# A change to a kernel

A Trainium2 kernel in raw Bass. Each change is traced through the code before it is run; then its result is given, and at the end why.

## The inputs

From the reference program:

~~~python
D_MODEL = 2048
BATCH = 1
SEQ = 256
DEPTH = 1
PLE_DIM = 256
MIX_WIDTH = D_MODEL
HG_KEY = 128
HG_VAL = 128
HG_WIDTH = MIX_WIDTH // 2
HG_HEADS = HG_WIDTH // HG_KEY
ATT_HEAD_DIM = 128
ATT_WIDTH = MIX_WIDTH - HG_WIDTH
ATT_HEADS = ATT_WIDTH // ATT_HEAD_DIM
DILATED_BRANCHES = ((128, 1), (512, 4), (2048, 16))
ATT_BLOCK = 128
CHUNK = 64
D_FF = 5632
CONV_WIDTH = 3
EPS = 1e-6
IN_SIZES = (HG_WIDTH, HG_WIDTH, HG_WIDTH, HG_WIDTH, ATT_WIDTH, ATT_WIDTH, ATT_WIDTH)
IN_COLS = sum(IN_SIZES)
Q_BLOCK = 128
MIX_WIDTH_2 = D_MODEL
DIFF_HEADS = 4
DIFF_QK_DIM = 128
DIFF_V_DIM = 2 * DIFF_QK_DIM
DIFF_WIDTH = DIFF_HEADS * DIFF_V_DIM
GMLP_CHUNK = 128
GMLP_GROUPS = 8
GMLP_GROUP_DIM = 128
GMLP_WIDTH = GMLP_GROUPS * GMLP_GROUP_DIM
IN_DIM = 3 * DIFF_HEADS * 2 * DIFF_QK_DIM // 2 * 2 // 2 * 1 + 0
IN_DIM = 2 * (DIFF_HEADS * 2 * DIFF_QK_DIM) + DIFF_WIDTH + 2 * GMLP_WIDTH
NUM_BUCKETS = 32
MAX_DISTANCE = 128
FFN_HIDDEN = ((8 * D_MODEL // 3 + 255) // 256) * 256
def setup_inputs(seed=0):
    out = dict(first_inputs(seed))
    for name, value in second_inputs(seed + 1).items():
        if name != "x":
            out[name + "_2"] = value
    return out
def setup_inputs(seed=0):
    import zlib
    import numpy as np
    out = dict(_drawn_inputs(seed))
    spreads = {}
    factors = {'conv_b': 2.922,
     'ffn_norm_g_2': 2.906,
     'lambda_q1_2': 5.532,
     'lambda_k2_2': 64.0,
     'subln_g_2': 3.622,
     'gmlp_ln_g_2': 5.632,
     'gmlp_ln_b_2': 23.254,
     'gmlp_b_2': 4.703}
    for name, (base, spread) in spreads.items():
        noise = np.random.default_rng([zlib.crc32(name.encode()), seed]).standard_normal(out[name].shape)
        drawn = base * np.exp(spread * noise) if base else spread * noise
        out[name] = __import__('jax').numpy.asarray(drawn.astype(out[name].dtype))
    for name, factor in factors.items():
        out[name] = (out[name] * factor).astype(out[name].dtype)
    return out
~~~

## The kernel

This version passes the check below. Parts that the changes do not touch are left out, as marked.

~~~python
import itertools
from contextlib import ExitStack
import concourse.bass as bass
import numpy as np
from concourse import mybir
ALU = mybir.AluOpType
ACT = mybir.ActivationFunctionType
AX = mybir.AxisListType
F32 = mybir.dt.float32
F32R = mybir.dt.float32r
U32 = mybir.dt.uint32
P = 128
S = 256
D = 2048
KT = D // P
# ... lines 16 to 18 left out
HH = 8
# ... lines 20 to 22 left out
OUT_ORDER = (2, 3, 0, 1)
# ... lines 24 to 48 left out
RAW = 4
# ... lines 50 to 64 left out
def stream_plan():
    plan, chunk, group, used = {}, 0, 0, [0] * RAW
    last = [None] * RAW
    for name, iters, body, per in PHASES:
# ... lines 69 to 76 left out
        plan[name] = dict(iters=iters, body=body, per=per, chunk=chunk, group=group,
                          used=list(used), uses=uses, back=back)
        chunk += iters * body
        group += 2 * IN1_ROWS if name == "in1" else 6 if name == "in2" else iters * 2 if name in COLUMN_PHASES else 0
        used = [u + iters * n for u, n in zip(used, uses)]
    return plan
def two_blocks_program(nc: bass.Bass, t: dict, out: bass.AP):
    plan = stream_plan()
    ctx = ExitStack()
    with ctx:
# ... lines 87 to 89 left out
        def sem(name):
            if name not in sems:
                sems[name] = ctx.enter_context(nc.semaphore(name))
            return sems[name]
# ... lines 94 to 104 left out
        ident = sb("ident", [P, P])
# ... lines 106 to 109 left out
        with nc.sbuf_tensor("ff", [P, 16, S], F32) as ff:
            pass
        ff_place = sb("ff_place", [P, 12, S])
        p_x = sb("p_x", [P, 2, 2 * S], F32R)
        ff_sum = [ff[:, 4 * i:4 * i + 4, :] for i in range(2)]
        ff_out = [ff[:, 4 * i + 8:4 * i + 12, :] for i in range(2)]
        eps = sb("eps", [P, 1])
        stat = sb("stat", [P, 64])
        lam = sb("lam", [P, 8])
        tok = sb("tok", [P, 90])
        lb = sb("lb", [P, 4 * HH])
# ... lines 121 to 126 stand in the diff
        col = {}
        at = 0
        for rows in ROW_TILES:
# ... lines 130 to 136 left out
        def xw(a, n):
            return xa_work[:, a:a + n]
        def ffw(a, n):
            return ff[:, :, :].rearrange("p k t -> p (k t)")[:, a:a + n]
        def tiles(ap):
            return ap.rearrange("p (k t) -> p k t", t=S)
# ... lines 143 to 159 left out
        hg_k = ffw(0, 2048)
# ... lines 161 to 166 left out
        y_rows = {"out1": gw(14336, 4096).rearrange("p (a c) -> p a c", a=2),
                  "down1": xw(4096, 4096).rearrange("p (a c) -> p a c", a=2)}
        final_rows = gw(14336, 4096).rearrange("p (a c) -> p a c", a=2)
        gain_row = {"out1": gw(12288, 2048), "down1": ffw(0, 2048), "out": gw(12288, 2048)}
        square_out = {"out1": gw(4096, 1024), "down1": ffw(2048, 1024), "up": gw(5120, 1024), "in2": gw(8192, 1024),
                      "glu": gw(10240, 1024), "out": gw(10240, 1024)}
        glu_gate, glu_rows = [ap.rearrange("p (a c) -> p a c", a=2) for ap in (ffw(2048, 1024), ffw(0, 1024))]
        block_turned, staged = ffw(3072, 1024), ffw(1024, 1024)
        query_rows, query_turned = ffw(2048, 1024).rearrange("p (a c) -> p a c", a=2), ffw(3072, 1024)
        h_turned = {"in2": xw(4096, 1024), "glu": gw(14336, 1024), "pg2": xw(6144, 1024)}
        h_staged = {"in2": xw(5120, 1024), "glu": gw(15360, 1024), "pg2": xw(7168, 1024)}
# ... lines 178 to 180 left out
        sigmoids = {"pg1": [ffw(0, 1024), ffw(1024, 1024)], "pg2": [gw(8192, 1024), gw(9216, 1024)]}
        pe_out = {"pe1": gw(8192, 4096), "pe2": gw(10240, 4096)}
        pe_back = {"pe1": xw(0, 4096), "pe2": ffw(0, 4096)}
# ... lines 184 to 190 left out
        def block_columns(turned, a):
            return turned.rearrange("p (j a k r) -> p a k j r", j=4, a=2, r=32)[:, a]
        def staged_half(blocks, a):
            return blocks.rearrange("p (i a k r) -> p a k i r", i=4, a=2, r=32)[:, a]
# ... lines 195 to 200 left out
        def in_blocks(ap):
            return ap.rearrange("p k (i r) -> p k i r", r=32)
        def turn_bank(q):
            return 4 + 2 * (q % 2)
        bias = gw(10240, 1024).rearrange("p (h k) -> p h k", h=4)
# ... lines 206 to 212 stand in the diff
        ln_rows = [ffw(2048, 1024), ffw(3072, 1024)]
        in2_tok = gw(4096, 2048).rearrange("p (a h e) -> p a h e", a=2, h=4)
        vn_tok = gw(8192, 2048).rearrange("p (a n c) -> p a n c", a=2, c=P)
        spatial_out = gw(6144, 2048)
        factor_u = [xw(4608 + 1024 * n, 1024) for n in range(2)]
        diff_rows = ffw(0, 2048)
        lam_in = gw(5376, 512)
        p0 = gw(8192, 1024).rearrange("p (n k) -> p n k", n=8)
        p1 = ffw(2048, 2048).rearrange("p (n k) -> p n k", n=8)
        pt_att = gw(9216, 3072)
        av_tok = gw(12288, 2048).rearrange("p (n e) -> p n e", e=P)
        d0 = xw(0, 1024).rearrange("p (n k) -> p n k", n=8)
        d1 = xw(1024, 2048).rearrange("p (n k) -> p n k", n=8)
        def row_source(name):
            src = t["conv_w"][0, int(name[-1])] if name[:-1] == "conv_w" else \
                t[name] if name == "final_norm_g_2" else t[name][0]
            return src.rearrange("(n c) -> n c", c=P)
        g_high = g[:, FT - KT:FT, :]
        FACTORS = {"in1": ("ln_mix_pre", xa), "out1": (None, g), "up": ("ln_ffn_pre", xa), "pg1": (None, g),
# ... lines 232 to 235 left out
        def chunk_no(ph, i, j):
            return plan[ph]["chunk"] + i * plan[ph]["body"] + j
        def iterations(eng, ph, body, peel=0, unroll=False, tail=0):
            n = plan[ph]["iters"]
            if unroll or n - peel - tail < 2:
# ... lines 241 to 249 left out
        def steps(by_iteration):
            return lambda i: by_iteration[i]() if isinstance(i, int) and i in by_iteration else None
        def positions(by_chunk):
            return {j: steps({c // 8: f for c, f in by_chunk.items() if c % 8 == j}) for j in range(8)}
# ... lines 254 to 256 left out
        def _(sp):
            def weight(w, k0, nk, c0, n):
                return w.rearrange("(k p) n -> p k n", p=P)[:, k0:k0 + nk, bass.ds(c0, n)]
            def load(ph, i, j, src, peeled=True):
# ... lines 261 to 268 left out
                sp.dma_start(raw[s][:, :].rearrange("p (k n) -> p k n", k=k), src).then_inc(sem(f"raw_landed{s}"), 16)
            def columns(ph, mats, width, kts=KT, at=None, order=None, peel=0, column=None, after=None):
                def body(i):
                    for j in range(plan[ph]["body"]):
                        if at and j in at:
                            at[j](i)
                        if ph == "in1" and isinstance(i, int) and i == 0 and j < RAW:
                            continue
                        gr, q = divmod(j, kts // 4)
                        w = mats[gr]
                        if order:
                            q = order[q]
                        load(ph, i, j, weight(w[0], 4 * q, 4, (column(i) if column else i * width) + w[1], 512), peel > 0)
                    if after:
                        after(i)
                iterations(sp, ph, body, peel=peel, unroll=order is not None)
# ... lines 285 to 313 left out
            def block_column(dram, j):
                return bass.AP(dram.tensor, dram.offset + 256 * j, [[1024, 32], [32 * 1024, 4], [1, 256]])
            def block_rows(ap, j):
                return ap[32 * j:32 * (j + 1), :].rearrange("p (i m) -> p i m", i=4)
# ... lines 318 to 325 left out
            def take_queries(n):
                def take(i):
                    if i == 3 + n // 2:
# ... lines 329 to 331 left out
                        for j in range(4):
                            sp.dma_start(block_rows(query_blocks[n], j), block_column(up_turned_dram, j)).then_inc(sem("blocks_loaded"), 16)
# ... lines 334 to 336 left out
            columns("in1", [(t["w_in"][0], 0), (t["w_in"][0], 512)], 1024, peel=7,
                    at={1: both(put_queries(0), put_queries(2)), 2: both(take_queries(0), take_queries(2)),
                        5: both(put_queries(1), put_queries(3)), 6: both(take_queries(1), take_queries(3))},
                    column=lambda i: 1024 * IN1_ORDER[i], after=lambda i: store_bias() if i == 0 else None)
            def load_row(name, src):
                sp.dma_start(gain_row[name], src.broadcast_to([P, D])).then_inc(sem("gain_row_landed"), 16)
            def load_down_row(i):
                sp.wait_ge(sem("up_low"), plan["up"]["iters"])
                load_row("down1", t["ln_ffn_post"])
            def load_final_row(i):
# ... lines 347 to 357 stand in the diff
                sp.dma_start(embeds_dram[no - 1], pe_out[ph]).then_inc(sem("pe_stored"), 16)
            def take_back(ph):
                no = int(ph[-1])
                sp.wait_ge(sem("pe_stored"), 16 * no)
                sp.dma_start(pe_back[ph], embeds_dram[no - 1]).then_inc(sem("pe_loaded"), 16)
            def take_first(i):
                sp.wait_ge(sem("chunks_multiplied"), plan["down1"]["chunk"])
                take_back("pe1")
            def take_second(i):
                sp.wait_ge(sem("glu_low"), plan["glu"]["iters"])
# ... lines 368 to 371 left out
            def take_blocks(n):
                sp.wait_ge(sem("blocks_stored"), n * 16 + 16 * BEFORE_GLU)
                for j in range(4):
                    sp.dma_start(block_rows(staged, j), block_column(turned_dram, j)).then_inc(sem("blocks_loaded"), 16)
# ... lines 376 to 378 left out
            def take_up_blocks(i, gr):
                sp.wait_ge(sem("blocks_stored"), i * 32 + (16 * gr + 16 + 16 * IN1_TURNS))
                for j in range(4):
                    sp.dma_start(block_rows(up_staged, j), block_column(up_turned_dram, j)).then_inc(sem("blocks_loaded"), 16)
# ... lines 383 to 390 left out
            def take_h(i):
                sp.wait_ge(sem("up_summed1"), plan["up"]["iters"])
# ... lines 393 to 401 left out
            def take_h_blocks(ph, q):
                sp.wait_ge(sem("blocks_stored"), 16 * (h_block_no(ph, q) + 1))
                if q:
                    sp.wait_ge(sem("factor_ready"), FACTOR[ph] + q)
                for j in range(4):
                    sp.dma_start(block_rows(h_staged[ph], j), block_column(up_turned_dram, j)).then_inc(sem("blocks_loaded"), 16)
# ... lines 408 to 416 stand in the diff
                        5: earlier(lambda i: put_up_blocks(i - 1, 1)), 6: put_h},
                    after=lambda i: put_away("pe1") if isinstance(i, int) and i == 0 else None)
            w = t["w_down"][0]
# ... lines 420 to 426 stand in the diff
                    peel=1,
                    at={2: at_step(1, lambda: put_h_blocks("in2", 0)), 3: at_step(1, lambda: take_h_blocks("in2", 0)),
# ... lines 429 to 431 left out
            for hd in range(4):
                skew = bass.AP(bias_dram.tensor, bias_dram.offset + hd * 512, [[1, P], [1, S]])
# ... lines 434 to 440 left out
            columns("in2", [(t["w_in_2"][0], 0), (t["w_in_2"][0], 512)], 1024, peel=5,
                    column=lambda i: 1024 * IN2_ORDER[i])
            columns("out2", [(t["w_out_2"][0], 0), (t["w_out_2"][0], 512)], 1024, peel=2,
                    at={1: at_step(1, lambda: put_h_blocks("glu", 0)), 2: at_step(1, lambda: take_h_blocks("glu", 0)),
                        5: at_step(1, lambda: put_h_blocks("glu", 1)), 6: at_step(1, lambda: take_h_blocks("glu", 1))})
            columns("glu", [(t["ffn_w1_2"][0], 0), (t["ffn_w3_2"][0], 0)], 512, peel=2,
                    at={6: earlier(put_blocks), 7: earlier(take_blocks)})
            w = t["ffn_w2_2"][0]
            columns("down2", [(w, 0), (w, 512)], 1024, kts=FT,
                    at={6: lambda i: put_blocks(plan["glu"]["iters"]), 7: lambda i: take_blocks(plan["glu"]["iters"]),
                        8: take_second,
                        16: lambda i: put_h_blocks("pg2", 0), 17: lambda i: take_h_blocks("pg2", 0)})
            columns("down2b", [(w, 1024), (w, 1536)], 1024, kts=FT,
                    at={5: lambda i: put_h_blocks("pg2", 1), 6: lambda i: take_h_blocks("pg2", 1),
                        16: lambda i: put_h_blocks("pg2", 2), 17: lambda i: take_h_blocks("pg2", 2)})
            columns("pg2", [(t["pl_w_gate_2"][0], 0), (t["pl_w_gate_2"][0], 512)], 1024, at={6: load_final_row}, peel=2)
# ... lines 457 to 461 left out
        def bank(n, k=1):
            return ps[:, n:n + k, :].rearrange("p b c -> p (b c)")
# ... lines 464 to 480 left out
        def _(pool):
# ... lines 482 to 520 left out
            def up_products(i):
# ... lines 522 to 526 left out
                pool.tensor_tensor(g[:, bass.ds(i * 4, 4), S:2 * S], ff_sum[1][:, :, :],
                                   g[:, bass.ds(i * 4, 4), 0:S].bitcast(F32), ALU.subtract).then_inc(sem("up_low"), 1)
# ... lines 529 to 550 left out
        def _(act):
            A = nc.scalar.activation
            def high(ph, i, j):
# ... lines 554 to 561 left out
                A(w_hi[j % SPLIT][:, :], raw[s][:, :], ACT.Copy).then_inc(sem("w_hi_ready"), 1)
            def root_table(cell=63):
# ... lines 564 to 585 left out
            def turned_high(ph, q):
                gain, x = FACTORS[ph]
                act.wait_ge(sem("turned"), TURNED[ph] + q + 1)
                src = bank(turn_bank(q), 2)
# ... lines 590 to 604 left out
            def high_part(x, q, src):
                A(x[:, 4 * q:4 * q + 4, 0:S], src, ACT.Copy).then_inc(sem("factor_high"), 1)
            def first(f):
                return lambda i: f() if isinstance(i, int) and i == 0 else None
            def stream(ph, at=None, peel=0, unroll=False, tail=0, started=False, late=False):
                at = at or {}
                last = ph == NPH[-1]
                final = (plan[ph]["iters"] - 1, plan[ph]["body"] - 1)
                def body(i):
                    for j in range(plan[ph]["body"]):
                        if not (last and i == plan[ph]["iters"] - 1 and j + SPLIT >= plan[ph]["body"]) \
                                and not (late and (i, j) == final) and not (started and isinstance(i, int) and i == 0 and j == 0):
                            high(ph, i, j + SPLIT)
                        if j in at:
                            at[j](i)
                iterations(act, ph, body, peel=peel, unroll=last or unroll, tail=tail)
# ... lines 621 to 628 left out
            A(stat[:, 12:13], eps[:, 0:1], ACT.Copy).then_inc(sem("table_loaded"), 1)
# ... lines 630 to 635 left out
            def x_square(a):
                for landed in ("x_first_landed", "x_landed0", "x_landed1", "x_landed2"):
                    act.wait_ge(sem(landed), 32)
                A(ffw(a * D, D), x_in[:, a * D:(a + 1) * D], ACT.Square, accum_out=tok[:, a:a + 1]).then_inc(sem("x_squared"), 1)
# ... lines 640 to 646 left out
            A(w_hi[0][:, 0:1024], raw[0][:, 0:1024], ACT.Copy).then_inc(sem("first_half_high"), 1)
# ... lines 648 to 650 left out
            A(w_hi[0][:, 1024:2048], raw[0][:, 1024:2048], ACT.Copy).then_inc(sem("w_hi_ready"), 1)
# ... lines 652 to 663 left out
            def gate_sigmoid():
                act.wait_ge(sem("banks_read"), 2)
                A(z[:, 2048:4096], z[:, 2048:4096], ACT.Sigmoid).then_inc(sem("f_sigmoid"), 1)
            def query_silu():
                act.wait_ge(sem("banks_read"), 4)
# ... lines 669 to 693 left out
            def probabilities(rows_, c):
                act.wait_ge(sem("att_inverse"), 1)
                for n in range(8):
                    A(rows_[:, n, :], rows_[:, n, :], ACT.Copy, scale=stat[:, c + n:c + n + 1]).then_inc(sem("att_probs"), 1)
            def turned_probabilities(n, at, b):
                act.wait_ge(sem("att_transposed"), n)
                A(pt_att[:, at:at + 1024], bank(b, 2), ACT.Copy).then_inc(sem("att_probs_copied"), 1)
# ... lines 701 to 713 left out
            def hgrn_high(q):
                act.wait_ge(sem("hg_turned"), q + 1)
                for k in range(4):
                    last = A(g[:, 4 * q + k, 0:S], bank(4 + 2 * q, 2)[:, k * S:(k + 1) * S], ACT.Copy,
                             scale=c_of("hgrn_norm", 4 * q + k, 1))
                last.then_inc(sem("factor_high"), 1)
            stream("in1", unroll=True, at=positions({
# ... lines 721 to 735 left out
                35: lambda: rows(4, 12288, 0, ACT.Copy),
                slot(7) + 1: lambda: decay(7),
                39: lambda: rows(5, 12288, 1, ACT.Copy),
                40: lambda: exponentials(1, p1),
                42: lambda: exponentials(2, p0),
                43: lambda: rows(6, 4096, 0, ACT.Copy),
# ... lines 742 to 744 left out
                47: lambda: rows(7, 4096, 1, ACT.Copy),
# ... lines 746 to 749 left out
                53: head_roots,
                55: lambda: (rows(9, 6144, 1, ACT.Silu), hgrn_high(0))}))
# ... lines 752 to 759 stand in the diff
                    act.wait_ge(sem("embed_half"), 2 * (no - 1) + n // 2 + 1)
                else:
                    act.wait_ge(sem("chunks_multiplied"), chunk_no(ph, 0, n // 2) + 1)
                A(pe_out[ph][:, 1024 * n:1024 * (n + 1)], bank(2 * (n % 2), 2), ACT.Copy).then_inc(sem("pe_read"), 1)
# ... lines 764 to 771 stand in the diff
            high("out1", 1, 9)
            embed_group("pe1", 0)
            embed_group("pe1", 1)
# ... lines 775 to 786 left out
            def up_evacuation(i, gr):
# ... lines 788 to 793 left out
                for a in range(2):
                    last = A(up_rows[:, a, :], bank(2 * gr + a), ACT.Copy, scale=tok[:, NORMS["up"] + 12 + a:NORMS["up"] + 13 + a])
                last.then_inc(sem("up_rows"), 1)
            def up_columns(i, gr):
                act.wait_ge(sem("blocks_loaded"), i * 128 + (64 * gr + 64 + 64 * IN1_TURNS))
                if not (isinstance(i, int) and i == 0):
                    act.wait_ge(*((sem("up_low"), i) if gr else (sem("up_conv0"), i * 8)))
                for a in range(2):
                    last = A(in_blocks(ff_sum[gr][:, :, a * P:(a + 1) * P]), staged_half(up_staged, a), ACT.Copy)
                last.then_inc(sem(f"up_summed{gr}"), 1)
            def affine(ph, gr):
                def f(i):
# ... lines 806 to 808 left out
                    for n in range(4):
                        c = i * 4 + (44 * gr + n)
                        A(ff_out[gr][:, n, :], ff_sum[gr][:, n, :], ACT.Identity,
                          bias=cols[:, bass.ds(c + col["conv_b"], 1)],
                          scale=cols[:, bass.ds(c + col["conv_w2"], 1)]).then_inc(sem(f"{ph}_tap{gr}"), 1)
                return f
            def gelu_gate(i):
                act.wait_ge(sem("up_conv0"), i * 8 + 8)
                A(ff_out[0][:, :, :], ff_out[0][:, :, :], ACT.Gelu_apprx_tanh).then_inc(sem("up_gate_ready"), 1)
# ... lines 818 to 825 left out
            def glu_high(i):
                act.wait_ge(sem("blocks_loaded"), i * 64 + 64 * (BEFORE_GLU + 1))
                for a in range(2):
                    last = A(in_blocks(g[:, bass.ds(i * 4, 4), a * P:(a + 1) * P]), staged_half(staged, a), ACT.Copy)
                last.then_inc(sem("glu_high"), 1)
            def product_high(i):
                act.wait_ge(sem("up_product"), i + 1)
                A(g[:, bass.ds(i * 4, 4), 0:S], ff_sum[1][:, :, :], ACT.Copy).then_inc(sem("up_high"), 1)
# ... lines 834 to 844 left out
            stream("up", {0: lambda i: (first(lambda: token_roots("up"))(i), earlier(affine("up", 0))(i), earlier(product_high_stored, 2)(i)),
# ... lines 846 to 848 left out
            ups = plan["up"]["iters"]
            stream("down1", unroll=True, at={
                0: lambda i: (affine("up", 0)(ups - 1), product_high(ups - 2)),
# ... lines 852 to 858 stand in the diff
                10: lambda i: mixed_square("down1", 2, 0, done("down1b", 0, 10), HALVES["down1b"] + 1),
                20: lambda i: root_table()})
            mixed_square("down1", 3, 1, done("down1b", 0, 21), HALVES["down1b"] + 2)
            token_roots("down1")
# ... lines 863 to 879 left out
            stream("pg1", unroll=True, started=True, late=True, at={
                0: steps({1: lambda: (row_squares("in2", 1), staged_high("in2", 0))}),
                3: lambda i: sigmoid("pg1", 2 * i),
                4: lambda i: (row_squares("in2", 2 * i), steps({1: lambda: staged_high("in2", 1)})(i)),
                5: steps({1: lambda: turned_high("in2", 2)}),
                7: steps({0: lambda: sigmoid("pg1", 1)})})
            sigmoid("pg1", 3)
            high("pg1", 1, 9)
            def masks_turned():
                act.wait_ge(sem("ws_transposed"), 1)
                A(gw(11264, 1024), bank(0, 2), ACT.Copy).then_inc(sem("ws_ready"), 1)
                act.wait_ge(sem("bias_flipped"), 1)
                A(gw(10240, 1024), bank(2, 2), ACT.Copy).then_inc(sem("bias_flipped"), 1)
# ... lines 893 to 898 left out
            def diff_values(gr):
                act.wait_ge(sem("chunks_multiplied"), done("in2", 3, 4 * gr + 3))
                for a in range(2):
                    last = A(gw(4096 + 1024 * a + 512 * gr, 512), bank(2 * gr + a), ACT.Copy,
# ... lines 903 to 916 left out
            def factor_gelu(gr):
                act.wait_ge(sem("banks_read"), plan["in2"]["group"] + 5 + gr)
# ... lines 919 to 922 left out
            def map_copies():
                act.wait_ge(sem("diff_transposed"), 1)
                A(xw(3072, 1536), bank(4, 3), ACT.Copy).then_inc(sem("diff_probs_copied"), 1)
# ... lines 926 to 978 left out
            def last_sigmoid(a):
                A(sigmoids["pg2"][1][:, 512 * a:512 * (a + 1)], bank(2 + a), ACT.Sigmoid).then_inc(sem("last_sigmoid"), 1)
                root_table(60 + a)
# ... lines 982 to 999 left out
            A(o, o, ACT.Copy, scale=tok[:, NORMS["out"] + 13:NORMS["out"] + 14]).then_inc(sem("out_rows"), 1)
# ... lines 1001 to 1003 left out
        def _(pe):
            mm = nc.tensor.matmul
            def turn(ph, q):
# ... lines 1007 to 1012 left out
                for k in range(4):
                    for a in range(2):
                        last = nc.tensor.transpose(bank(turn_bank(q), 2)[:, k * S + a * P:k * S + (a + 1) * P],
                                                   h_rows[:, a, (4 * q + k) * P:(4 * q + k + 1) * P],
                                                   mirror if a and ph == "in1" else ident[:, :])
                last.then_inc(sem("turned"), 1)
            def spread_scale(ph):
                pe.wait_ge(sem("scale_diagonal"), SPREAD[ph])
                for a in range(2):
                    last = mm(bank(7)[:, a * P:(a + 1) * P], ones[:, :], part[:, a * P:(a + 1) * P], start=True, stop=True)
# ... lines 1023 to 1036 stand in the diff
                return mm(ps[:, 4 * gr + n, 0:S], lo[:, k, w], x[:, 0:S], start=False, stop=end)
            def by_narrow_columns(gr, n, k, x, hi, lo, begin, end):
                w = slice(n * P, (n + 1) * P)
# ... lines 1040 to 1055 left out
            def group_free(ph, i, gr):
                first_groups = plan[ph]["group"]
                if ph == "in1":
# ... lines 1059 to 1063 left out
                    elif n:
                        pe.wait_ge(sem("banks_read"), n - 1)
                elif ph == "out1":
# ... lines 1067 to 1074 left out
                elif ph == "down1":
                    pe.wait_ge(sem("up_rows"), plan["up"]["iters"] * 2 + (gr - 1))
# ... lines 1077 to 1093 left out
                elif ph == "out2":
                    pe.wait_ge(sem("banks_read"), first_groups + gr - 1)
                elif ph == "in2" and i == 2:
                    pe.wait_ge(sem("banks_read"), first_groups + 3)
# ... lines 1098 to 1101 left out
                else:
                    pe.wait_ge(sem("banks_read"), first_groups + i * 2 + (gr - 1))
# ... lines 1104 to 1116 left out
            def stream(ph, x, ready=None, order=None, at=None, middle=None, tail=0, peel=0, unroll=False, inside=None):
# ... lines 1118 to 1182 left out
            def embedding(ph, after, turned):
                no = int(ph[-1])
                pe.wait_ge(sem("p_ready"), no)
# ... lines 1186 to 1283 left out
            def turn_probabilities(n):
# ... lines 1285 to 1293 left out
                for k in range(8):
                    src = p0[:, k, :] if n == 2 else p1[:, k, n * P:(n + 1) * P]
# ... lines 1296 to 1307 left out
            def recurrent_rows():
                pe.wait_ge(sem("factor_ready"), FACTOR["out1"] + 2)
# ... lines 1310 to 1317 left out
            def turn_recurrent(q):
                pe.wait_ge(sem("hg_gated"), q + 1)
                for k in range(4):
                    for a in range(2):
                        last = nc.tensor.transpose(bank(4 + 2 * q, 2)[:, k * S + a * P:k * S + (a + 1) * P],
                                                   hg_rows[:, 1024 * a + (4 * q + k) * P:1024 * a + (4 * q + k + 1) * P],
                                                   mirror if a else ident[:, :])
                last.then_inc(sem("hg_turned"), 1)
            stream("in1", xa, ("factor_ready", 0), unroll=True,
# ... lines 1327 to 1336 left out
                slot(6) + 4: lambda: (level(6), attention_scores(1)),
                slot(7) + 4: lambda: (level(7), attention_scores(2)),
                46: lambda: (turn_probabilities(0), turn_probabilities(1)),
# ... lines 1340 to 1350 stand in the diff
                   inside={(0, 2): lambda: turn("pg1", 2), (1, 0): lambda: turn("pg1", 3)},
                   at={6: steps({1: lambda: turn("in2", 2)})})
            G = plan["in2"]["group"]
            def turn_masks():
                pe.wait_ge(sem("banks_read"), G + 1)
                pe.wait_ge(sem("ws_masked"), 1)
                for n in range(8):
                    last = nc.tensor.transpose(bank(0, 2)[:, n * P:(n + 1) * P], ws_in[:, n, :], ident[:, :])
# ... lines 1359 to 1367 left out
            def late_maps():
                pe.wait_ge(sem("banks_read"), G + 4)
# ... lines 1370 to 1374 left out
            def transpose_maps():
                pe.wait_ge(sem("diff_probs"), 1)
                for n in range(12):
                    hd = n % 4
                    src = d0[:, 2 * hd, :] if n < 4 else d1[:, 2 * hd, (n // 4 - 1) * P:(n // 4) * P]
                    last = nc.tensor.transpose(bank(4, 3)[:, n * P:(n + 1) * P], src, ident[:, :])
# ... lines 1381 to 1389 left out
            def diff_attend():
                pe.wait_ge(sem("spatial_copied"), 1)
                pe.wait_ge(sem("rows_read"), 14)
                ptd = xw(3072, 1536).rearrange("p (n q) -> p n q", q=P)
# ... lines 1394 to 1423 left out
        def _(dve):
# ... lines 1425 to 1430 left out
            def low(ph, i, j):
# ... lines 1432 to 1435 left out
                V.tensor_tensor(w_lo[j % SPLIT][:, :], raw[j % RAW][:, :], w_hi[j % SPLIT][:, :].bitcast(F32),
                                ALU.subtract).then_inc(sem("w_lo_ready"), 1)
# ... lines 1438 to 1446 left out
            def scale_diagonal(at, second=None):
                for a in range(2):
                    order = second if a and second is not None else ident[:, :]
# ... lines 1450 to 1462 left out
            def mixed_gains(name, n, gr):
# ... lines 1464 to 1468 left out
                dve.wait_ge(sem("mixed_squared"), 8 * (name == "down1") + 8)
                token_sums(name)
            def mixed_add(name, q):
                dve.wait_ge(sem("mixed_read"), 4 * (name == "down1") + q + 1)
# ... lines 1473 to 1479 left out
            def turned_low(ph, q):
                gain, x = FACTORS[ph]
                src = tiles(bank(turn_bank(q), 2))
# ... lines 1483 to 1514 left out
            def low_part(x, q, src):
                highs[0] += 1
                dve.wait_ge(sem("factor_high"), highs[0])
                V.tensor_tensor(x[:, 4 * q:4 * q + 4, S:2 * S], src, x[:, 4 * q:4 * q + 4, 0:S].bitcast(F32),
                                ALU.subtract).then_inc(sem("factor_ready"), 1)
            def first(f):
                return lambda i: f() if isinstance(i, int) and i == 0 else None
            def stream(ph, evac=None, peel=0, at=None, unroll=False, tail=0, started=False, before=None, early=False):
                pl = plan[ph]
                last = ph == NPH[-1]
                per = pl["per"]
                at = at or {}
                def skipped(i, j):
                    late = {"out1": 1, "down1b": 1}.get(ph, 0)
                    return isinstance(i, int) and (i == pl["iters"] - 1 and j >= pl["body"] - late
                                                   or started and i == 0 and j == 0)
                def begun(i, j):
                    return ph == "in1" and isinstance(i, int) and i == 0 and j < 2
                def body(i):
                    for j in range(pl["body"]):
                        if before and j in before:
                            before[j](i)
                        if early and j % per == per - 1:
                            dve.wait_ge(sem("chunks_multiplied"), chunk_no(ph, i, j) + 1)
                            evac(i, j // per)
                        if not (last and i == pl["iters"] - 1 and j + SPLIT >= pl["body"]):
                            if not skipped(i, j) and not begun(i, j):
                                low(ph, i, j + SPLIT)
                        if j in at:
                            at[j](i)
                        if evac and not early and j % per == per - 1 and not (last and (i, j) == (pl["iters"] - 1, pl["body"] - 1)):
                            dve.wait_ge(sem("chunks_multiplied"), chunk_no(ph, i, j) + 1)
                            evac(i, j // per)
                iterations(dve, ph, body, peel=peel, unroll=last or unroll, tail=tail)
# ... lines 1549 to 1572 left out
            def first_difference(half, ready, done_):
                c = slice(1024 * half, 1024 * (half + 1))
                dve.wait_ge(sem(ready), 1)
                V.tensor_tensor(w_lo[0][:, c], raw[0][:, c], w_hi[0][:, c].bitcast(F32), ALU.subtract).then_inc(sem(done_), 1)
# ... lines 1577 to 1593 left out
            def x_scale():
# ... lines 1595 to 1599 left out
                V.tensor_tensor(lb[:, 0:8], c_of("lb_logits", 0, 8), c_of("lb_logits", 0, 8), ALU.subtract).then_inc(sem("lb_centered"), 1)
# ... lines 1601 to 1614 left out
            def evac_second(i, gr):
# ... lines 1616 to 1618 left out
                src = tiles(bank(2 * gr, 2))
                if i < 2:
                    sum_halves(gr, dst).then_inc(sem("groups_summed"), 1)
                    dve.wait_ge(sem("groups_summed"), 2 * i + gr + 5)
                    src = dst
                V.tensor_tensor(dst, src, over_tiles(scale[:, :], 4), ALU.mult).then_inc(sem("banks_read"), 1)
# ... lines 1625 to 1631 left out
            def evac_first(i, gr, late=False):
                if i in (2, 3):
                    turn_queries(2 * i + gr - 4)
                if i < IN1_ROWS and ((i, gr) != (1, 1) or late):
# ... lines 1636 to 1639 left out
                    src = dst if i < 2 else tiles(bank(2 * gr, 2))
                    V.tensor_tensor(dst, src, over_tiles(scale[:, :], 4), ALU.mult).then_inc(sem("banks_read"), 1)
# ... lines 1642 to 1672 left out
            def relative(l):
# ... lines 1674 to 1696 left out
                if m == CHUNK:
# ... lines 1698 to 1701 left out
                    V.tensor_tensor(mirrored[:, :, 0, :], sums[:, :, 0, CHUNK:CHUNK + 1].broadcast_to([P, HH, CHUNK]),
                                    sums[:, :, 0, 0:CHUNK], ALU.subtract).then_inc(sem("level_rel"), 1)
# ... lines 1704 to 1709 left out
                V.tensor_tensor(block_half(chunks, m, 0), ref, s_late, ALU.subtract).then_inc(sem("level_rel"), 1)
# ... lines 1711 to 1732 left out
            def merge(l):
# ... lines 1734 to 1739 left out
                for a in range(2):
                    mask = level_mask[:, l - 1, a, :].rearrange("p (o b m) -> p o b m", o=1, m=m).broadcast_to([P, HH, 64 // m, m])
                    src = bank(4, 2).rearrange("p (n a b m) -> p n a b m", n=HH, a=2, m=m)[:, :, a, :, :]
# ... lines 1743 to 1783 left out
            def hgrn_low(q):
                gained_low(g, q, bank(4 + 2 * q, 2).rearrange("p (k t) -> p k t", t=S), "hgrn_norm")
            stream("in1", evac_first, unroll=True, at=positions({
# ... lines 1787 to 1824 left out
                50: attention_low,
                53: normed_rows,
                54: lambda: gate_rows(0),
# ... lines 1828 to 1837 stand in the diff
            mixed_add("out1", 1)
            turned_low("up", 0)
            low("pe1", 0, SPLIT)
            turned_low("up", 1)
            mixed_add("out1", 2)
            mixed_add("out1", 3)
# ... lines 1844 to 1858 left out
            def turn_up(i, gr):
# ... lines 1860 to 1864 left out
                for a in range(2):
                    last = V.transpose(block_columns(up_block_turned, a), up_rows[:, a, :].rearrange("p (k j c) -> p k j c", k=4, c=32))
                last.then_inc(sem("blocks_turned"), 1)
            def convolve(i, gr, tap):
                for n in range(4):
                    if tap == 1:
                        dve.wait_ge(sem(f"up_tap{gr}"), i * 4 + (n + 1))
                    else:
                        dve.wait_ge(sem(f"up_conv{gr}"), i * 8 + (n + 1))
                    c = i * 4 + (44 * gr + n + col[f"conv_w{2 - tap}"])
                    V.scalar_tensor_tensor(ff_out[gr][:, n, tap:S], ff_sum[gr][:, n, 0:S - tap], cols[:, bass.ds(c, 1)],
                                           ff_out[gr][:, n, tap:S], ALU.mult, ALU.add).then_inc(sem(f"up_conv{gr}"), 1)
            def earlier_tap(gr, tap):
                return lambda i: None if isinstance(i, int) and i == 0 else convolve(i - 1, gr, tap)
            stream("up", turn_up, peel=1, started=True,
                   at={0: first(lambda: row_sums("up")), 1: lambda i: (first(lambda: norm_scale("up"))(i), earlier_tap(0, 1)(i)),
                       2: earlier_tap(0, 2), 4: earlier_tap(1, 1), 5: earlier_tap(1, 2)})
# ... lines 1882 to 1888 stand in the diff
            low("down1b", 0, 23)
            mixed_add("down1", 1)
            turned_low("pg1", 0)
            low("pe2", 0, SPLIT)
            turned_low("pg1", 1)
            mixed_add("down1", 2)
            mixed_add("down1", 3)
# ... lines 1896 to 1907 left out
            stream("pg1", lambda i, gr: gate("pg1", 2 * i + gr), unroll=True, started=True,
                   at={0: steps({1: lambda: turn_h("in2", 1)}), 1: steps({1: lambda: staged_low("in2", 0)}),
                       4: steps({0: lambda: turn_h("in2", 0), 1: lambda: staged_low("in2", 1)}), 5: steps({1: lambda: turned_low("in2", 2)})})
            dve.wait_ge(sem("lam_exp"), 1)
            then(V.tensor_tensor(lam[:, 4:5], lam[:, 3:4], lam[:, 2:3], ALU.subtract))
# ... lines 1913 to 1941 left out
            def masked_maps(n, rows, b, w):
                dve.wait_ge(sem("diff_scores"), n + 1)
                dve.wait_ge(sem("bias_masked"), 1)
                src = bank(b, w // 64).rearrange("p (h m k) -> p h m k", m=2, k=w)
# ... lines 1946 to 2090 left out
~~~

## The check

Each version is built for the chip and then run in the instruction-level simulator with its race detector on. The run must end, and the outputs must be finite and agree with the reference within bounds. A version can fail by a data race, a semaphore race, a deadlock, NaN or inf, wrong values, a read of memory that it has not written, or a refusal by the build. The simulator fills memory that was never written with NaN and refuses most reads of bytes that still belong to an earlier tile. The race detector takes semaphore waits and drains, with what follows from them, as order. Queue order serves between TensorE's matmuls and transposes, except in the row-tile case below; on another engine it does not order a compute instruction's write after an earlier compute instruction's read, whatever the distance. It also counts as data races, when nothing orders them, two engines on one PSUM bank and 32-partition quadrant, reads included; two matmuls from different row tiles of one tiling mode into one bank and quadrant; and two Pool instructions in which different Q7 cores both read or both write the same 16 partitions, the cores being counted from each operand's start partition. A wait on an engine's compute instruction covers its earlier compute instructions. Most reads of SBUF or PSUM bytes last written under another tensor's name are refused, padding included.

## Change 1, to the kernel above

~~~diff
--- before.py
+++ after.py
@@ -121,6 +121,7 @@
         ps = ctx.enter_context(nc.psum_tensor("ps", [P, 8, 512], F32))
         embeds_dram = nc.dram_tensor("embeds", (2, P, 4096), F32, kind="Internal").ap()
         up_turned_dram = nc.dram_tensor("up_turned_rows", (P, 1024), F32, kind="Internal").ap()
+        p_dram = nc.dram_tensor("p_turned_rows", (P, 512), F32, kind="Internal").ap()
         h_dram = nc.dram_tensor("h_rows", (3, P, 1024), F32, kind="Internal").ap()
         turned_dram = nc.dram_tensor("turned_rows", (P, 1024), F32, kind="Internal").ap()
         bias_dram = nc.dram_tensor("bias_rows", (4, 512), F32, kind="Internal").ap()
@@ -206,7 +207,7 @@
         ws_t = gw(11264, 1024).rearrange("p (n i) -> p n i", n=8)
         ws_in = gw(12288, 1024).rearrange("p (n j) -> p n j", n=8)
         bs_row = gw(13312, 1024)
-        p_in = ff_out[0][:, 0:2, :].rearrange("p a d -> p (a d)")
+        p_turned, p_in = [ffw(2560, 512), xw(7680, 512)], [ffw(2048, 512), xw(5632, 512)]
         bias_row = gw(4736, 512)
         rb_in = gw(5248, 32)
         flip = xw(6656, P)
@@ -347,11 +348,20 @@
                 if i == 0:
                     sp.wait_ge(sem("chunks_multiplied"), plan["pg2"]["chunk"])
                     load_row("out", t["final_norm_g_2"].rearrange("(o d) -> o d", o=1))
-            def load_p(src):
-                sp.dma_start(p_in.rearrange("p (a d) -> p a d", a=2), src).then_inc(sem("p_landed"), 16)
+            def put_p(n):
+                sp.wait_ge(sem("p_turned"), n)
+                sp.dma_start(p_dram, p_turned[n - 1]).then_inc(sem("p_landed"), 16)
+            def take_p(n):
+                sp.wait_ge(sem("p_landed"), 96 * n - 64)
+                for j in range(4):
+                    column = bass.AP(p_dram.tensor, p_dram.offset + P * j, [[512, 32], [32 * 512, 4], [1, P]])
+                    sp.dma_start(block_rows(p_in[n - 1], j), column).then_inc(sem("p_landed"), 16)
+            def load_p(n, src):
+                sp.dma_start(p_in[n - 1].rearrange("p (a d) -> p a d", a=2), src).then_inc(sem("p_landed"), 16)
             def load_second_p(i):
                 sp.wait_ge(sem("up_product"), plan["up"]["iters"])
-                load_p(t["p_2"][0, 0].rearrange("(a p) d -> p a d", p=P))
+                sp.wait_ge(sem("p_landed"), 96)
+                load_p(2, t["p_2"][0, 0].rearrange("(a p) d -> p a d", p=P))
             def put_away(ph):
                 no = int(ph[-1])
                 sp.wait_ge(sem("pe_read"), 4 * no)
@@ -408,9 +418,10 @@
             def at_step(n, f):
                 return lambda i: f() if i == n else None
             sp.wait_ge(sem("att_out"), 1)
-            load_p(t["p"][0, 0].rearrange("(a p) d -> p a d", p=P))
+            load_p(1, t["p"][0, 0].rearrange("(a p) d -> p a d", p=P))
             load_row("out1", t["ln_mix_post"])
-            columns("out1", [(t["w_out"][0], 0), (t["w_out"][0], 512)], 1024, order=OUT_ORDER)
+            columns("out1", [(t["w_out"][0], 0), (t["w_out"][0], 512)], 1024, order=OUT_ORDER,
+                    at={7: lambda i: put_p(1) if i == 0 else None, 0: lambda i: take_p(1) if i == 1 else None})
             embedding("pe1", t["w_pe"][0])
             columns("up", [(t["w_up"][0], 0), (t["w_up"][0], FF)], 512, peel=2,
                     at={1: earlier(lambda i: put_up_blocks(i - 1, 0)), 2: earlier(lambda i: take_up_blocks(i - 1, 0)),
@@ -420,7 +431,8 @@
             columns("down1", [(w, 0), (w, 512)], 1024, kts=FT,
                     at={1: lambda i: put_up_blocks(plan["up"]["iters"] - 1, 0), 2: lambda i: take_up_blocks(plan["up"]["iters"] - 1, 0),
                         5: lambda i: put_up_blocks(plan["up"]["iters"] - 1, 1), 6: lambda i: take_up_blocks(plan["up"]["iters"] - 1, 1),
-                        9: take_h, 11: load_second_p, 13: load_down_row, 14: take_first})
+                        9: take_h, 11: load_second_p, 13: load_down_row, 14: take_first,
+                        19: lambda i: put_p(2), 20: lambda i: take_p(2)})
             columns("down1b", [(w, 1024), (w, 1536)], 1024, kts=FT)
             embedding("pe2", t["pl_w_up_2"][0])
             columns("pg1", [(t["w_pg"][0], 0), (t["w_pg"][0], 512)], 1024,
@@ -752,8 +764,10 @@
             def done(ph, i, j):
                 return chunk_no(ph, i, j) + 1
             def embed(n):
-                act.wait_ge(sem("p_transposed"), n)
-                A(p_x[:, :, 0:S], tiles(bank(7)), ACT.Copy).then_inc(sem("p_high"), 1)
+                act.wait_ge(sem("p_landed"), 96 * n)
+                for a in range(2):
+                    last = A(in_blocks(p_x[:, :, a * P:(a + 1) * P]), staged_half(p_in[n - 1], a), ACT.Copy)
+                last.then_inc(sem("p_high"), 1)
             def embed_group(ph, n):
                 no = int(ph[-1])
                 if n % 2 == 0:
@@ -764,8 +778,7 @@
             stream("out1", unroll=True, late=True, at={
                 0: steps({0: lambda: hgrn_high(1)}),
                 3: lambda i: mixed_square("out1", 2 * i, 0, done("out1", i, 3), HALVES["out1"] + 2 * i + 1),
-                5: steps({0: lambda: embed(1)}),
-                6: steps({1: root_table}),
+                6: steps({0: lambda: embed(1), 1: root_table}),
                 7: steps({0: lambda: mixed_square("out1", 1, 1, done("out1", 0, 7), HALVES["out1"] + 2)})})
             mixed_square("out1", 3, 1, done("out1", 1, 7), HALVES["out1"] + 4)
             token_roots("out1")
@@ -852,7 +865,7 @@
                 2: lambda i: second_values(ups - 1),
                 3: lambda i: gelu_gate(ups - 1),
                 6: lambda i: product_high(ups - 1),
-                9: lambda i: embed(2),
+                18: lambda i: embed(2),
                 10: lambda i: mixed_square("down1", 0, 0, done("down1", 0, 10), HALVES["down1"] + 1),
                 21: lambda i: mixed_square("down1", 1, 1, done("down1", 0, 21), HALVES["down1"] + 2)})
             stream("down1b", unroll=True, late=True, at={
@@ -1023,14 +1036,6 @@
                 if ph == "in1":
                     last = mm(bank(7)[:, S:S + 1], mirror, tok[:, 5:6], start=True, stop=True)
                 last.then_inc(sem("scale_spread"), 1)
-            def transpose_p(ph, n):
-                pe.wait_ge(sem("p_landed"), 16 * n)
-                pe.wait_ge(sem("banks_read"), plan[ph]["group"])
-                for k in range(2):
-                    for a in range(2):
-                        last = nc.tensor.transpose(bank(7)[:, k * S + a * P:k * S + (a + 1) * P],
-                                                   p_in[:, a * S + k * P:a * S + (k + 1) * P], ident[:, :])
-                last.then_inc(sem("p_transposed"), 1)
             def by_columns(gr, n, k, x, hi, lo, begin, end):
                 w = slice(n * P, (n + 1) * P)
                 mm(ps[:, 4 * gr + n, :], hi[:, k, w], x, start=begin, stop=False)
@@ -1340,11 +1345,11 @@
                 52: recurrent_rows}))
             stream("out1", g, ("factor_ready", FACTOR["out1"]), order=(4, 5, 0, 1), unroll=True,
                    middle={0: steps({0: lambda: turn_recurrent(0)})},
-                   at={1: steps({0: lambda: turn_recurrent(1)}), 4: steps({0: lambda: transpose_p("out1", 1)})})
+                   at={1: steps({0: lambda: turn_recurrent(1)})})
             embedding("pe1", 3, "up")
             stream("up", xa, ("factor_ready", FACTOR["up"]), peel=1,
                    inside={(0, 2): lambda: turn("up", 2), (1, 0): lambda: turn("up", 3)})
-            stream("down1", g, ("up_low", 0), unroll=True, at={9: lambda i: transpose_p("down1", 2)})
+            stream("down1", g, ("up_low", 0), unroll=True)
             stream("down1b", g, ("up_low", 0), unroll=True)
             embedding("pe2", 7, "pg1")
             stream("pg1", g, ("factor_ready", FACTOR["pg1"]), unroll=True,
@@ -1828,10 +1833,17 @@
                 55: lambda: (gate_rows(1), hgrn_low(0))}))
             def embed_parts(n):
                 dve.wait_ge(sem("p_high"), n)
-                V.tensor_tensor(p_x[:, :, S:2 * S], tiles(bank(7)), p_x[:, :, 0:S].bitcast(F32), ALU.subtract)\
-                    .then_inc(sem("p_ready"), 1)
+                for a in range(2):
+                    last = V.tensor_tensor(in_blocks(p_x[:, :, S + a * P:S + (a + 1) * P]), staged_half(p_in[n - 1], a),
+                                           in_blocks(p_x[:, :, a * P:(a + 1) * P].bitcast(F32)), ALU.subtract)
+                last.then_inc(sem("p_ready"), 1)
+            def turn_p(n):
+                dve.wait_ge(sem("p_landed"), 96 * n - 80)
+                for a in range(2):
+                    last = V.transpose(block_columns(p_turned[n - 1], a), p_in[n - 1][:, a * S:(a + 1) * S].rearrange("p (k j c) -> p k j c", k=2, c=32))
+                last.then_inc(sem("p_turned"), 1)
             stream("out1", lambda i, gr: mixed_gains("out1", 2 * i + gr, gr), unroll=True,
-                   at={0: steps({0: lambda: hgrn_low(1)}), 6: steps({0: lambda: embed_parts(1)})})
+                   at={0: steps({0: lambda: hgrn_low(1)}), 1: steps({0: lambda: turn_p(1)}), 6: steps({0: lambda: embed_parts(1)})})
             inverse_roots("out1")
             mixed_add("out1", 0)
             low("out1", 1, 9)
@@ -1882,7 +1894,7 @@
             ups = plan["up"]["iters"]
             stream("down1", lambda i, gr: mixed_gains("down1", gr, gr), unroll=True,
                    at={1: lambda i: convolve(ups - 1, 0, 1), 2: lambda i: convolve(ups - 1, 0, 2), 3: lambda i: convolve(ups - 1, 1, 1),
-                       4: lambda i: convolve(ups - 1, 1, 2), 10: lambda i: embed_parts(2)})
+                       4: lambda i: convolve(ups - 1, 1, 2), 12: lambda i: turn_p(2), 18: lambda i: embed_parts(2)})
             stream("down1b", lambda i, gr: mixed_gains("down1", 2 + gr, gr), unroll=True)
             inverse_roots("down1")
             mixed_add("down1", 0)
~~~

### Trace

1. The diff, in order.
 - A new DRAM tensor `p_dram` (P, 512).
 - `p_in` becomes two places, `ffw(2048, 512)` and `xw(5632, 512)`. `p_turned` is new: `ffw(2560, 512)` and `xw(7680, 512)`.
 - SP gains `put_p` and `take_p`. `load_p` takes `n`, and `load_second_p` also waits `p_landed` 96.
 - SP positions: `put_p(1)` at out1 (0,7), `take_p(1)` at (1,0), `put_p(2)` and `take_p(2)` at down1 19 and 20.
 - ACT `embed` reads `p_in` in two copies instead of bank 7. It moves from out1 (0,5) to (0,6) and from down1 9 to 18.
 - PE loses `transpose_p` (bank 7, `p_transposed`) and its two calls.
 - DVE `embed_parts` reads `p_in`. `turn_p` is new at out1 (0,1) and down1 12. `embed_parts(2)` moves from 10 to 18.

2. Semaphore values of `p_landed`. `load_p(1)` brings 16, and `turn_p(1)` waits 96-80 = 16. `put_p(1)` brings 32, and `take_p(1)` waits 96-64 = 32. Four block DMAs bring 96, and `embed(1)` waits 96. In the second round `load_second_p` waits 96, the load brings 112, and `turn_p(2)` waits 192-80 = 112. `put_p(2)` brings 128, `take_p(2)` waits 128, the four bring 192, and `embed(2)` waits 192. Can a wait pass on a mixture of DMAs in flight? The Trainium skill (DMA page) warns of this for a shared semaphore. Here each wait equals the total of all DMAs issued up to it, and the next DMA is issued only after that total or a later event. So no partial sum can meet a wait. `p_turned` is waited at 1 and 2 and raised once per call.

3. Deadlock in out1. out1 has two iterations of eight chunks. `high("out1", 1, 9)` after a stream that leaves out j=7 gives SPLIT = 2. SP stops at (0,7) on `p_turned` 1, with chunks 0 to 6 already issued or bounded by earlier use. DVE reaches `turn_p(1)` at (0,1) after `low` of chunk 3 and `hgrn_low(1)`. Those need chunk 3's load, the PE's first chunks and `turn_recurrent(1)`, none of which need chunk 7. `load_p(1)` precedes the columns on SP. Then load 7 goes out and `take_p(1)` runs before load (1,0). ACT at (0,6) first does `high` of chunk 8, whose load follows `take_p(1)` on SP, then waits 96. DVE at (0,6) waits `p_high` 1. Nothing SP needs for `take_p(1)` lies behind these waits.

4. Deadlock in down1. kts=44 gives 11 chunks per group, 22 in all. `load_second_p` stands at 11 and needs only `up_product`, which is an up event drained in the first down1 positions. DVE `turn_p(2)` at 12 follows `low` of chunk 14. SP's 13 and 14 wait for `up_low` and for earlier chunks. So SP reaches 14, DVE turns, and `put_p(2)` at 19 passes. ACT and DVE at 18 handle chunk 20, loaded just after `take_p(2)`. No cycle forms; the cost is only delay.

5. Are the values right? `p_in` holds token 128a+32i+r on partition 32i+r. The transpose input `"p (k j c)"` with k=2, c=32 is [P,2,4,32]. `block_columns` of 512 has 4·2·k·32, so k=2, and also gives [P,2,4,32]. Row 32i+c of `p_turned` is thus (j, a, k, r), with stride 128 for j. `take_p` reads offset `P * j`, `[[512, 32], [32 * 512, 4], [1, P]]`, that is (c, i, m), into `block_rows`, [32, 4, 128]. Partition 32j+c then holds (i, a, k, r). `staged_half` gives [P, k, i, r], and `in_blocks(p_x[:, :, a*P:...])` has the same shape. p_x[32j+c, k, 128a+32i+r] is feature 128k+32j+c of that token, as the deleted PE transpose gave. The low part subtracts at the same places.

6. Operand legality. The DVE transpose is SBUF to SBUF in 32x32 blocks, fp32, in the form of `turn_up`. Both `tensor_tensor` inputs start at partition 0, so the quadrant hazard of the Vector engine page does not arise. SBUF DMA patterns take partitions from dim 0 (`block_rows`), and the partition blocking stays on the DRAM side.

7. The first-round bytes. `ffw(2048, 2048)` was `p1`, the attention scores. Is `ffw(2560, 512)` free when DVE writes it? `turn_p(1)` waits `p_landed` 16, and SP waits `att_out` before that load, so it stands behind the same event as `p_in`. Some views (1024-wide `hg_rows` halves among them) are defined in lines left out; the printed lines show no other user there in out1. `p_x` occupies ff's last four tiles, from 3072 on, so `p_turned[0]`, ending at 3072, does not touch it.

8. `take_p(1)` overwrites `p_in[0]`, which DVE read. `put_p` waits `p_turned`, raised by the last transpose, and that covers the first. Next, `affine` in up writes `ff_out[0]` on ACT over bytes DVE read in `embed_parts(1)`. ACT's `up_columns` waits `blocks_loaded`, SP having waited for the turned blocks raised by DVE in up, later than `embed_parts(1)`. ACT's own reads are covered too, since DVE waited `p_high`.

9. `p_dram` reuse. Round two writes it in `put_p(2)`; the reads of `take_p(1)` are complete at 96, which SP waits in `load_second_p`. All 512 columns are written before any read.

10. The second-round bytes. `xw(5632, 512)` and `xw(7680, 512)` lie in xa, the stationary operand of up. `up_product` at the full count needs the last up groups evacuated, so PE's reads are over. `pe_back["pe1"]` is `xw(0, 4096)`, disjoint. `y_rows["down1"]` is `xw(4096, 4096)` as two rows of 2048: columns 1536 to 2047 of row 0 are 5632..6143, of row 1 7680..8191. Both new places are precisely quarter 3. down1 evacuates `mixed_gains("down1", gr, gr)`, quarters 0 and 1 only; quarter 3 comes in down1b. The body of `mixed_gains` is left out, so quarter n covering columns 512n is read from its arguments.

11. Is that quarter-3 write ordered after the p reads? DVE waited `p_high` 2 for ACT's reads, and ACT waited 192, covering the `put_p(2)` read. DVE's own reads need more than queue order: the evacuation waits `chunks_multiplied` for down1b's chunks, whose matmuls waited `w_lo_ready` from DVE lows after `embed_parts(2)`. That closes it. `h_staged["in2"]` at `xw(5120, 1024)` is used only in pg1.

12. What hung on the deleted `p_transposed`? `embed(2)` writes `p_x`, which PE read in pe1, and formerly the PE transpose ordered this. ACT's `mixed_square` at position 10 waits `done("down1", 0, 10)`, a PE event after pe1, before position 18. `ff_out[1]` aliases `p_x`; its product was waited by ACT in `product_high(ups - 1)` at 6. `p_x` is written and then read under its own name.

13. Bank 7. After `turn_recurrent(1)` its next printed PE writer is `spread_scale`, which waits `scale_diagonal` from DVE. DVE has by then passed `hgrn_low(1)`, which waited for ACT's `factor_high`. No removed wait leaves a gap there.

14. Weighing. Counts, shapes and SP ordering all agree. The riskiest new access is `turn_p(2)` and `take_p(2)` in quarter 3 of `y_rows["down1"]`; `mixed_gains("down1", 2 + gr, gr)` in down1b, behind `chunks_multiplied`, closes it. Remaining doubt rests on views in the omitted lines. The forecast is a pass.

Verdict before the run: it passes the check (chance of passing: 83 in 100).

### Result

The version passed the check. It also gave the right result on a Trainium2 chip.

## Why change 1 passed

A near version failed with a data race:

~~~text
RaceCondition: Single-core race (core 0)
READ(ff) without proper synchronization with prior op WRITE(p_x) which is Activation instruction #192, but this READ is only synchronized with Activation instructions through #189.
Prior Instruction I-1620 : ACT Activation wait:S[p_landed]>=96 out=[dt.float32r@p_x_set:[[1024, 128], [512, 2], [1, 128]]] in=[dt.float32@ff_set+3584:[[4096, 128], [32, 2], [128, 4], [1, 32]], 0, 1, 0] func=ActivationFunctionType.Copy 
Current Instruction I-1621 : ACT Activation out=[dt.float32r@p_x_set+128:[[1024, 128], [512, 2], [1, 128]]] in=[dt.float32@ff_set+3648:[[4096, 128], [32, 2], [128, 4], [1, 32]], 0, 1, 0] func=ActivationFunctionType.Copy  update:S[p_high]++1
~~~

From that version to this one (the hunks that bear on the fault; 5 others are left out):

~~~diff
--- before.py
+++ after.py
@@ -208,5 +208,5 @@
         ws_in = gw(12288, 1024).rearrange("p (n j) -> p n j", n=8)
         bs_row = gw(13312, 1024)
-        p_turned, p_in = ffw(3072, 512), ffw(3584, 512)
+        p_turned, p_in = [ffw(2560, 512), xw(7680, 512)], [ffw(2048, 512), xw(5632, 512)]
         bias_row = gw(4736, 512)
         rb_in = gw(5248, 32)
~~~

What broke the near version was the place of `p_in`. `p_x` stands on bytes that `ff` also covers: `ff_place` takes 12 × 256 = 3072 columns and `p_x` the next 1024, so `p_x` is columns 3072 to 4095 of `ff`.

The near version set `p_turned, p_in = ffw(3072, 512), ffw(3584, 512)`, so `p_in` was the k = 1 half of `p_x`. `embed` copies twice. The first copy (I-1620) writes `p_x` columns 0 to 127 and 512 to 639, which are `ff` 3072 to 3199 and 3584 to 3711. The second (I-1621) reads `ff` from 3648 on, so 3648 to 3711 are already overwritten. The message names this pair: read of `ff`, earlier write of `p_x`, both on ACT, with no wait between. The rule comes from the check: off TensorE, queue order does not serve. A wait would not have saved the values, since the source was destroyed before its read; that part was not run on a chip.

This version's line `[ffw(2560, 512), xw(7680, 512)], [ffw(2048, 512), xw(5632, 512)]` keeps round one inside 2048 to 3071, ending where `p_x` begins, and puts round two in `xa_work`, through `xw`. Both rounds read bytes that `embed` does not write.

The trace in hindsight. The forecast was right. Step 7 decided it: `p_x` occupies `ff` from 3072 on and `p_turned[0]` ends at 2560 + 512 = 3072; `p_in[0]` ends at 2560. Step 4 is wrong in one phrase: `load_second_p` does not need only `up_product`, since this change also makes it wait `p_landed` 96, as steps 2 and 9 say. That count is reached in out1, before `embed(1)` goes on, so the conclusion of step 4 stands. Step 10's quarters recount correctly: 5632 to 6143 and 7680 to 8191.

Step 13 rests on left-out lines: the calls of `spread_scale` are not printed, and `turn` with odd q also writes banks 6 and 7. Steps 7, 10, 11 and 12 lean on unprinted bodies too (other views of `ff` and `xa`, `mixed_gains`, the matmul's waits, `mixed_square`). The pass settles these for the simulator's checks, and the chip run gave right values.

To carry over. When a staging buffer is placed in a view of a tensor whose tail is also another tensor, add up both column ranges and check that no copy's destination covers bytes it or a later copy still reads.
